# A change to a kernel

A Trainium2 kernel in raw Bass. Each change is traced through the code before it is run; then its result is given, and at the end why.

## The inputs

From the reference program:

~~~python
D_MODEL = 2048
BATCH = 1
SEQ = 256
DEPTH = 2
N_EVEN = (DEPTH + 1) // 2
N_ODD = DEPTH // 2
Q_BLOCK = 128
EPS = 1e-6
NEG_INF = -1e30
NSA_HEADS = 8
NSA_KV_HEADS = 2
NSA_GROUP = NSA_HEADS // NSA_KV_HEADS
NSA_HEAD_DIM = 128
CMP_LEN = 32
CMP_STRIDE = 16
CMP_HIDDEN = 256
SLC_LEN = 64
SLC_TOPN = 16
WINDOW = 512
MLA_HEADS = 8
MLA_Q_RANK = 512
MLA_KV_RANK = 512
MLA_NOPE = 128
MLA_ROPE = 64
MLA_V = 128
ROPE_THETA = 10000.0
FOX_HEADS = 16
FOX_HEAD_DIM = D_MODEL // FOX_HEADS
REL_BUCKETS = 32
REL_MAX_DIST = 4096
FFN_HIDDEN = ((8 * D_MODEL + 2) // 3 + 255) // 256 * 256
EVEN_SPLITS = (NSA_HEADS * NSA_HEAD_DIM, 3 * 2 * NSA_KV_HEADS * NSA_HEAD_DIM, 3 * NSA_HEADS,
               MLA_Q_RANK, MLA_KV_RANK, MLA_ROPE)
EVEN_IN = sum(EVEN_SPLITS)
EVEN_MIX = NSA_HEADS * NSA_HEAD_DIM + MLA_HEADS * MLA_V
FOX_SPLITS = (D_MODEL, D_MODEL, D_MODEL, FOX_HEADS, D_MODEL)
FOX_IN = sum(FOX_SPLITS)
kernel_name = 'hybrid_nsa_mla_fox_trunk'
~~~

The reference program's inputs, by name, type and shape:

~~~text
x: float32 [1, 256, 2048]
c: float32 [1, 2048]
positions: int32 [1, 256]
rel_bias: float32 [32, 8]
ada_w: float32 [2, 2048, 12288]
ada_b: float32 [2, 12288]
norm_mix: float32 [2, 2048]
norm_ffn: float32 [2, 2048]
ffn_w1: float32 [2, 2048, 5632]
ffn_w3: float32 [2, 2048, 5632]
ffn_w2: float32 [2, 5632, 2048]
even_w_in: float32 [1, 2048, 3672]
even_w_out: float32 [1, 2048, 2048]
nsa_gate_b: float32 [1, 24]
nsa_cmp_pos_k: float32 [1, 32, 128]
nsa_cmp_w1_k: float32 [1, 4096, 256]
nsa_cmp_w2_k: float32 [1, 256, 128]
nsa_cmp_pos_v: float32 [1, 32, 128]
nsa_cmp_w1_v: float32 [1, 4096, 256]
nsa_cmp_w2_v: float32 [1, 256, 128]
mla_q_norm: float32 [1, 512]
mla_w_uq: float32 [1, 512, 1536]
mla_kv_norm: float32 [1, 512]
mla_w_ukv: float32 [1, 512, 2048]
fox_w_in: float32 [1, 2048, 8208]
fox_w_out: float32 [1, 2048, 2048]
fox_f_b: float32 [1, 16]
fox_q_norm: float32 [1, 128]
fox_k_norm: float32 [1, 128]
final_norm: float32 [2048]
~~~

## The kernel

This version passes the check below. Parts that the changes do not touch are left out, as marked.

~~~python
from contextlib import ExitStack
import numpy as np
import concourse.bass as bass
import concourse.mybir as mybir
F32, F32R, BF16, I32 = mybir.dt.float32, mybir.dt.float32r, mybir.dt.bfloat16, mybir.dt.int32
ALU, ACT, AX = mybir.AluOpType, mybir.ActivationFunctionType, mybir.AxisListType
P, T, D, FF = 128, 256, 2048, 5632
KT = D // P
EPS, NEG = 1e-6, -1e30
RING = 4
SH1, SC1, G1, SH2, SC2, G2 = range(6)
GATES = ((0, G1), (0, G2), (1, G1), (1, G2))
# ... lines 13 to 18 left out
    for kt in range(a, b)]
# ... lines 20 to 24 left out
C_ID, C_UT, C_ONE, C_NEG, C_THR, C_INV, C_CM, C_CN = 0, 128, 256, 384, 512, 513, 545, 575
C_BLK, C_LEAD, C_STACK, C_GROUP = 605, 609, 611, 643
C_ALL = 647
V_C, V_MIX, V_FFN, V_QN, V_KVN, V_FQ, V_FK, V_PK = 0, 16, 48, 80, 84, 88, 89, 90
V_PV, V_ADA, V_RB, V_RBS, V_GB, V_FB = 122, 154, 346, 354, 362, 386
# ... lines 30 to 41 left out
    for tb in range(2):
# ... lines 43 to 68 left out
def laid_out(a):
# ... lines 70 to 74 left out
    return {
        "even_in": tiled(even, [512 * i + 24 * (i > 4) for i in range(7)], 512), "even_gates": tiled(gates, [0], 88, KT)[0, 0],
# ... lines 77 to 79 left out
        "fox_in": tiled(fox, [*range(0, 3 * D, 512), *range(3 * D + 16, 4 * D + 16, 512)], 512), "fox_f": tiled(fox, [3 * D], 16, KT)[0, 0],
        "fox_out": tiled(a["fox_w_out"][0], wide, 512),
        "ffn_1": up(a["ffn_w1"]), "ffn_3": up(a["ffn_w3"]), "ffn_2": np.stack([tiled(a["ffn_w2"][layer], wide, 512) for layer in range(2)]),
        "ada_open": np.stack([tiled(a["ada_w"][0], range(D * seg, D * seg + D, 512), 512) for seg in (SH1, SC1)])}
class Unit:
    def __init__(self, kind, s, n, w_before, a_before, r_before, src=None, nk=0, cols=0, kt0=0, vec=None, kt=0):
        self.kind, self.s, self.n, self.w_before, self.a_before, self.r_before = kind, s, n, w_before, a_before, r_before
        self.src, self.nk, self.cols, self.kt0, self.vec, self.kt = src, nk, cols, kt0, vec, kt
        if kind == "a":
            self.vec, self.kt = ADA_ORDER[n]
class Chunk:
    def __init__(self, name, i, units, buf, before):
        self.name, self.i, self.units, self.buf, self.before = name, i, units, buf, before
        self.w = [u for u in units if u.kind == "w"]
        self.key = (name, i)
class Signal:
    def __init__(self, sem, known):
        self.sem, self.known, self.noted, self.value = sem, known, {}, 0
    def tick(self, ins, key, by=1):
        ins.then_inc(self.sem, by)
        self.value += by
        self.noted[key] = self.value
# ... lines 102 to 106 left out
class Plan:
# ... lines 108 to 110 left out
        self.kinds = []
    def unit(self, kind, **kw):
        u = Unit(kind, self.s, {"w": self.w, "a": self.a, "r": self.r}[kind], self.w, self.a, self.r, **kw)
        self.s += 1
        self.w += kind == "w"
        self.a += kind == "a"
# ... lines 117 to 127 stand in the diff
        c = Chunk(name, i, units, buf, self.last[buf])
        self.last[buf] = c.key
        return c
class Up:
    def __init__(self, plan, layer, part, first, n, ada):
        self.vec = ADA_ORDER[plan.a][0] if ada else None
        assert not ada or ADA_ORDER[plan.a][1] == 0
        self.layer, self.first, self.n, self.ada = layer, first, n, ada
        self.key = ("up", layer, part)
        self.peel = int(part == 0)
        self.na = 4 if ada else 0
        self.s0, self.w0, self.a0, self.before = plan.s, plan.w, plan.a, list(plan.last)
        self.first_units = []
        self.pattern = []
        for j in range(8):
            self.pattern.append(("w", j))
            if ada and j >= 4:
                self.pattern.append(("a", j - 4))
        assert len(self.pattern) % RING == 0
        assert plan.kinds[-RING:] == ["w"] * RING
        for i in range(n):
            for kind, j in self.pattern:
                u = plan.unit(kind, nk=4, cols=512)
                if i == 0 and kind == "w" and j < 2:
                    self.first_units.append(u)
        plan.last = [self.key + ("gate",), self.key + ("up",), None]
    def at(self, kind, j):
        return self.pattern.index((kind, j))
class Machine:
    def __init__(self, nc, t, ctx, known):
        self.nc, self.known, self.signals = nc, known, {}
        self.ctx = ctx
        def sb(name, shape, dt=F32):
            return ctx.enter_context(nc.sbuf_tensor(name, shape, dt))
        def overlay(*groups):
            size, made = 0, []
            for group in groups:
                with ExitStack() as one:
                    made.append([one.enter_context(nc.sbuf_tensor(n, s, d)) for n, s, d in group])
# ... lines 167 to 171 left out
        self.RAW = sb("RAW", [P, RING, 2048])
        self.WHI = sb("WHI", [P, 2, 2048], F32R)
        (self.WLO,), (_, self.BF) = overlay(
            [("WLO", [P, 2, 2048], F32R)],
            [("BF_ROOM", [P, 2048], F32), ("BF", [P, 2, 32, 32], F32)])
        ((self.AHI, self.ALO), (_, self.XG), (self.O, self.KN, self.RP, self.KRO, self.HCT, self.KCT, self.VCN)) = overlay(
            [("AHI", [P, KT, T], F32R), ("ALO", [P, KT, T], F32R)],
            [("XG_ROOM", [P, KT, T], F32), ("XG", [P, KT, T], F32)],
            [("O", [P, 16, T], F32), ("KN", [P, 8, T], F32), ("RP", [P, 2, 8, 64], F32), ("KRO", [P, 2, P], F32),
             ("HCT", [P, 2, 2, 30], F32), ("KCT", [P, 32], F32), ("VCN", [P, 2, P], F32)])
        (self.GHI, self.GLO), (self.PRO,), (self.XT, self.CQH, self.CQL), (_, self.QN), (self.KT_F, self.V_F) = overlay(
            [("GHI", [P, KT, T], F32R), ("GLO", [P, KT, T], F32R)],
            [("PRO", [P, RING, 2048], F32)],
            [("XT", [P, 16, T], F32), ("CQH", [P, 8, T], F32R), ("CQL", [P, 8, T], F32R)],
            [("XT_ROOM", [P, 8, T], F32), ("QN", [P, 8, T], F32)],
            [("KT_F", [P, 16, T], F32), ("V_F", [P, 4, 2, 512], F32)])
# ... lines 188 to 198 left out
        self.TF = sb("TF", [P, 4, T])
        (self.L, self.PT), (_, self.WTL) = overlay(
            [("L", [P, 2, 2, 384], F32), ("PT", [P, 2, 2, 384], F32)],
            [("WTL_ROOM", [P, 1024], F32), ("WTL", [P, 2048], F32R)])
        self.WTH = self.AHI[:, 8:16, :].rearrange("p k t -> p (k t)")
        self.CON = sb("CON", [P, C_ALL])
# ... lines 205 to 207 left out
        self.VC = sb("VC", [P, V_ALL])
# ... lines 209 to 237 left out
        self.GK = self.PT[0:88, 1, 0, 0:T]
# ... lines 239 to 248 left out
        self.PS = ctx.enter_context(nc.psum_tensor("PS", [P, 8, 512], F32))
        self.ID, self.UT, self.ONE = (self.CON[:, c:c + P] for c in (C_ID, C_UT, C_ONE))
        self.pro_full = [ctx.enter_context(nc.semaphore(f"pro_full{i}")) for i in range(RING)]
        self.raw_full = [ctx.enter_context(nc.semaphore(f"raw_full{i}")) for i in range(RING)]
# ... lines 253 to 264 left out
    def half(self, bank=7):
        return self.PS[:, bank, :].rearrange("p (j t) -> p j t", t=T)
    def eo_half(self, e):
        return self.half(2 if e < 2 else 7)
    def acc(self, buf):
        return self.PS[:, 2 * buf:2 * buf + 2, :]
    def tps(self, k):
        return self.PS[:, 4 + 2 * k:6 + 2 * k, :].rearrange("p a (b t) -> p (a b) t", t=T)
    def x_turned(self, g):
        return self.PS[:, 2 * (g % 2):2 * (g % 2) + 2, :].rearrange("p a (b t) -> p (a b) t", t=T)
    def scaled_rows(self, g):
        return (self.ST, self.S2)[g % 2][:].rearrange("p a (b t) -> p (a b) t", t=T)
    def rows_key(self, c, tb):
        return c.key if tb else (c.key, 0)
    def adder(self, vec):
        return self.ACC2 if vec == ADA_APART else self.ACC
    def make_plan(self, t):
        plan = self.plan = Plan()
        def rows(w, n, per=4):
            return [(w[k], per, n, per * k) for k in range(w.shape[0])]
        self.prologue, self.scales = [], []
        opening = [[], [], []]
        def scale_unit(g, i):
            self.scales.append(plan.unit("r", vec=(0, SC1), kt=4 * i, kt0=512 * g))
            self.prologue += [self.scales[-1], ("shift", g, i)]
        def weight_unit(c, g):
            src, nk, cols, kt0 = rows(t["even_in"][c], 512)[g]
            opening[c].append(plan.unit("w", src=src, nk=nk, cols=cols, kt0=kt0))
            self.prologue.append(opening[c][-1])
        for g in range(4):
            for i in range(3):
                scale_unit(g, i)
            weight_unit(0, g)
            scale_unit(g, 3)
# ... lines 299 to 311 stand in the diff
        for n, count in enumerate((1, 1, 1, 2, 1, 2, 1, 1)):
            src, nk, cols, kt0 = rows(t["even_out"][n % 2], 512)[n // 2]
            early[n % 2].append(plan.unit("w", src=src, nk=nk, cols=cols, kt0=kt0))
            self.out_ada.append([plan.unit("a") for _ in range(count)])
            self.out_order += [early[n % 2][-1]] + self.out_ada[-1]
        self.even_out = [plan.chunk("out0", i, rows(t["even_out"][i], 512), (0, 0, 4, 0)[i], early=early[i] if i < 2 else ()) for i in range(4)]
        def ffn(layer, ada_up, ada_down):
            parts = []
            for k, (first, n) in enumerate(((0, 4), (4, 4), (8, 3))):
                up = Up(plan, layer, k, first, n, ada_up[k])
                down = []
                for i in range(4):
                    ws = [(t["ffn_2"][layer, i, first + c], 4, 512, 4 * ((c + 1) % n)) for c in range(n)]
                    down.append(plan.chunk(f"down{layer}{k}", i, ws, ada_down[k][i]))
                parts.append((up, down))
# ... lines 327 to 330 left out
        self.fox_at = {kp: s for s, kp in enumerate(self.fox_kind)}
        first = [[], []]
        for g in range(4):
            for s in range(2):
                src, nk, cols, kt0 = rows(t["fox_in"][4 * s], 512)[g]
                first[s].append(plan.unit("w", src=src, nk=nk, cols=cols, kt0=kt0))
        self.fox_in = []
        for s, (kind, part) in enumerate(self.fox_kind):
            weights = [(t["fox_f"], KT, 16, 0)] if kind == "f" else rows(t["fox_in"][4 * "qkv".index(kind) + part], 512)
            self.fox_in.append(plan.chunk("fox", s, weights, 1, buf=2 if kind == "f" else s % 2 if s < 2 else (s + 1) % 2, early=first[s] if s < 2 else ()))
        self.fox_first = sorted(self.fox_in[0].w + self.fox_in[1].w, key=lambda u: u.s)
        self.fox_g = [plan.chunk("fox_g", i, rows(t["fox_in"][12 + i], 512), (3, 2, 3, 2)[i], buf=i % 2) for i in range(4)]
        self.fox_out = [plan.chunk("out1", i, rows(t["fox_out"][i], 512), (3, 3, 3, 0)[i], buf=i % 2) for i in range(4)]
        during = {("fox", 4): 0, ("fox", 5): 1, ("fox", 7): 2, ("fox", 8): 3, ("fox", 10): 4, ("fox", 11): 5, ("fox_g", 0): 6, ("fox_g", 1): 7}
        self.pair_in = {key: 12 + p for key, p in during.items()}
        self.ffns.append(ffn(1, (True, False, False), (none, none, none)))
        assert plan.a == len(ADA_ORDER) and plan.r == KT + 8
# ... lines 348 to 363 left out
        for layer in range(2):
# ... lines 365 to 395 left out
        if key in (("even_in", 5), ("even_in", 6)):
            return ("tf_ready", key)
        if key[0] in ("eo", "up", "fox_g"):
# ... lines 399 to 410 left out
def sync_program(block, nc, t, out, m):
    @block.sync
    def _(sp):
        kinds = m.plan.kinds
        def load(u):
            if u.s >= RING:
                if kinds[u.s - RING] == "r":
                    sp.wait_ge(m["row_used"].sem, u.r_before - sum(k == "r" for k in kinds[u.s - RING + 1:u.s]))
                elif kinds[u.s - RING] == "w":
                    sp.wait_ge(m["lo_ready"].sem, u.w_before - sum(k == "w" for k in kinds[u.s - RING + 1:u.s]))
                else:
                    sp.wait_ge(m["ada_used"].sem, u.a_before - sum(k == "a" for k in kinds[u.s - RING + 1:u.s]))
            slot, full = u.s % RING, m.raw_full[u.s % RING]
            if u.src is None:
                (layer, seg), kt = u.vec, u.kt
                if u.kind == "r":
                    sp.dma_start(m.RAW[:, slot, :], t["ada_open"][seg, u.kt0 // 512, kt // 4]).then_inc(full, 16)
                    return
                sp.dma_start(m.RAW[:, slot, :], t["ada_w"][layer][P * kt:P * kt + P, D * seg:D * seg + D]).then_inc(full, 16)
                return
            sp.dma_start(m.w_view(m.RAW, u), u.src).then_inc(full, 16)
        def load_chunks(chunks):
            for c in chunks:
                for u in c.units:
                    load(u)
        def load_up(up):
            w1, w3 = t["ffn_1"][up.layer], t["ffn_3"][up.layer]
            layer, seg = up.vec or (0, 0)
            def turn(i, first):
                for j, (kind, n) in enumerate(up.pattern):
                    held, k = up.pattern[j - RING]
                    ago = j < RING
                    if first and ago:
                        sp.wait_ge(m["lo_ready"].sem, up.w0 - (RING - 1 - j))
                    elif held == "w":
                        sp.wait_ge(m["lo_ready"].sem, i * 8 + (up.w0 + k + 1 - 8 * ago))
                    else:
                        sp.wait_ge(m["ada_used"].sem, i * 4 + (up.a0 + k + 1 - 4 * ago))
                    slot = (up.s0 + j) % RING
                    if kind == "a":
                        at = slice(P * n, P * n + P) if first else bass.ds(i * (4 * P) + P * n, P)
                        sp.dma_start(m.RAW[:, slot, :], t["ada_w"][layer][at, D * seg:D * seg + D]).then_inc(m.raw_full[slot], 16)
                    else:
                        at = slice(P * up.first, P * up.first + P) if first else bass.ds(i * P + P * up.first, P)
                        of = m.first_turn[n] if first and up.peel else n
                        sp.dma_start(m.RAW[:, slot, :], (w1 if of < 4 else w3)[of % 4][at, :]).then_inc(m.raw_full[slot], 16)
            turn(0, True)
            with sp.Fori(1, up.n) as i:
                turn(i, False)
        def load_shift(g, i):
            n = 4 * g + i
# ... lines 462 to 467 stand in the diff
        for n, u in enumerate(m.prologue):
            if isinstance(u, tuple):
# ... lines 470 to 480 stand in the diff
                    m["w2c_full"].tick(sp.dma_start(m.W2C[:, i], t[name][0].rearrange("(k p) n -> p k n", p=P)), "all", 16)
        load_chunks(m.mla_in)
        for u in m.out_order:
            load(u)
        load_chunks(m.even_out[2:])
        for up, down in m.ffns[0]:
            load_up(up)
            load_chunks(down)
        for u in sorted(m.fox_in[0].units + m.fox_in[1].units, key=lambda u: u.s):
            load(u)
        load_chunks(m.fox_in[2:])
        load_chunks(m.fox_g + m.fox_out)
        for up, down in m.ffns[1]:
            load_up(up)
            load_chunks(down)
        for tb in range(2):
            for half, name in enumerate(("result", "result_act")):
                cols = slice(1024 * half, 1024 * half + 1024)
                sp.wait_ge(m[name].sem, m[name].at(tb))
                m["stored"].tick(sp.dma_start(out[0, P * tb:P * tb + P, cols], m.X[:, tb, cols]), "all", 16)
        sp.wait_ge(m["stored"].sem, m["stored"].at("all"))
def gpsimd_program(block, nc, t, out, m):
    @block.gpsimd
    def _(pool):
        def wait(name, key):
            pool.wait_ge(m[name].sem, m[name].at(key))
        last_use = [("columns", 3), ("y_added", ("out0", 3)), ("y_added", ("down02", 3)), ("y_added", ("out1", 3))]
        for k, (layer, seg) in enumerate(GATES):
            wait(*last_use[k])
            for q in range(4):
                row = t["ada_b"][layer:layer + 1, D * seg + 512 * q:D * seg + 512 * q + 512]
                m["grow_bias"].tick(pool.dma_start(m.GSUM[32 * q:32 * q + 32, :], row.to_broadcast([32, 512])), k, 16)
# ... lines 513 to 522 left out
def scalar_program(block, nc, t, out, m):
    @block.scalar
    def _(act):
        A = nc.scalar.activation
        def wait(name, key):
            act.wait_ge(m[name].sem, m[name].at(key))
        prepared = set()
        def hi(u):
# ... lines 531 to 533 left out
            act.wait_ge(m.raw_full[u.s % RING], 16 * (u.s // RING + 1))
# ... lines 535 to 538 left out
            A(m.w_view(m.WHI, u), m.w_view(m.RAW, u), ACT.Copy).then_inc(m["hi_ready"].sem, 1)
# ... lines 540 to 545 left out
        def split_hi(key, dst, src):
            m["hi_split"].tick(A(dst, src, ACT.Copy), key)
# ... lines 548 to 590 left out
        def keep_x(n, i):
# ... lines 592 to 596 left out
            for j in range(4):
                kt = 4 * i + j
# ... lines 599 to 607 left out
        def highs(n, g, tb=None):
# ... lines 609 to 611 left out
            wait("tf_ready", ("norm", n, g, tb))
            for j in range(4):
                kt = 4 * g + j
# ... lines 615 to 631 left out
        for tb in range(2):
            m["x_full"].tick(act.dma_start(m.X[:, tb, :], t["x"][0, P * tb:P * tb + P, :]), "all", 16)
        wait("vec_full", 0)
        m["silu_done"].tick(A(m.COND[:], m.VC[:, V_C:V_C + KT], ACT.Silu), "cond")
# ... lines 636 to 639 left out
        def row_kept(g):
            wait("shift_used", 4 * g + 3)
            m["row_kept"].tick(A(m.ROWS, m.PS[:, 6, :], ACT.Copy), g)
        def opened(g):
            wait("gs_ready", ("open", g))
            for kt in range(4 * g, 4 * g + 4):
                m["hi_split"].tick(A(m.AHI[:, kt, :], m.XG[:, kt, :], ACT.Identity, scale=m.GS[:, 0, kt:kt + 1], bias=m.SHM[:, 0, kt:kt + 1]), ("norm", 0, kt))
        c0, c1, c2 = m.even_in[:3]
# ... lines 648 to 655 left out
        def even_first(c):
            if c.i == 7:
                wait("gates_in", c.key)
# ... lines 659 to 661 left out
            if c.i < 5:
                wait(*(("bias_sum", 5) if c.i < 2 else ("t_done", ("even_in", 0 if c.i == 2 else c.i - 1))))
                m["st_copied"].tick(A(m.S2[:] if c.i == 1 else m.ST[:], m.acc(c.buf), ACT.Copy), c.key)
                if c.i >= 3:
                    m["nv_ready"].tick(A(m.NV[:, c.i - 3], m.acc(c.buf)[:, :, 256:512], ACT.Copy), c.key)
# ... lines 667 to 675 stand in the diff
            if c.i == 4 and j == 3:
                wait("ang_ready", 0)
                m["trig_ready"].tick(A(m.SIN[:], m.ANG[:, 0:2, :], ACT.Sin), 0)
                m["trig_ready"].tick(A(m.COS[:], m.ANG[:, 2:4, :], ACT.Sin), 0)
        run(m.even_in[3:], even_first, even_second, between=even_between)
# ... lines 681 to 695 left out
        def selected_kept(p):
            h0, b = m.pairs[p][1], p % 2
            wait("rc_ready", p)
            wait("pv_done", p)
            for j in range(4):
                m["o_kept"].tick(A(m.O[:, h0 + j // 2, P * (j % 2):P * (j % 2) + P], m.PS[:, m.value_bank(p), P * j:P * j + P], ACT.Copy,
# ... lines 702 to 707 stand in the diff
                hi(m.mla_in[0].w[0])
            turned(p)
        wait("t_done", ("even_in", 6))
        act.wait_ge(m["row_used"].sem, m.cmp_in[1][-1].n + 1)
        m["st_copied"].tick(A(m.ST[:, :, 0:256], m.PS[:, 0, :].rearrange("p (i n) -> p i n", i=2), ACT.Copy), ("cmp", 1))
        def mla_evict(i):
# ... lines 714 to 716 left out
            heads = m.acc(c.buf)[:, :, 0:c.w[0].cols].rearrange("p b (h n) -> p b h n", h=2)
            m["st_copied"].tick(A(m.ST[:, :, 0:T].rearrange("p b (h n) -> p b h n", h=2), heads[:, :, :, 0:P], ACT.Copy), c.key)
            dst, h = (m.RP, 2 * i) if i < 4 else (m.MV, 2 * (i - 4))
            m["heads_kept"].tick(A(dst[:, :, h:h + 2, :], heads[:, :, :, P:], ACT.Copy), c.key)
        def mla_keep(i):
            wait("t_done", ("mla", i))
            dst, h = (m.QN, 2 * i) if i < 4 else (m.KN, 2 * (i - 4))
            m["qk_kept"].tick(A(dst[:, h:h + 2, :], m.half(), ACT.Copy), ("mla", i))
        def rope_keep(r):
            wait("t_done", ("rope", r))
            n = (2, 2, 1)[r]
            if r == 0:
                for j in range(2):
                    half = slice(64 * j, 64 * j + 64)
                    A(m.QRK[half, 5 * j, :], m.PS[half, 6, 0:T], ACT.Copy)
            skip = int(r == 0)
            src = m.PS[:, 6, T * skip:T * n].rearrange("p (j t) -> p j t", t=T)
# ... lines 734 to 737 left out
        def eo_high(e):
            wait("t_done", ("eo", e))
            split_hi(("eo", e), m.GHI[:, 2 * e:2 * e + 2, :], m.eo_half(e))
# ... lines 741 to 810 left out
        def ffn(parts, key, then, come, norm_in):
            for k, (up, down) in enumerate(parts):
# ... lines 813 to 816 left out
                def hi_at(i, j, apart=False):
                    s = up.at("w", j) if j < 8 else per
                    act.wait_ge(m.raw_full[(up.s0 + s) % RING], i * (16 * per // RING) + 16 * ((up.s0 + s) // RING + 1))
                    act.wait_ge(m["w_used"].sem, up.w0 if apart else i * 8 + (up.w0 + j - 1))
                    A(m.WHI[:, (up.w0 + j) % 2, :], m.RAW[:, (up.s0 + s) % RING, :], ACT.Copy).then_inc(m["hi_ready"].sem, 1)
# ... lines 822 to 925 left out
        units = m.fox_first
# ... lines 927 to 941 left out
        for tb in range(2):
# ... lines 943 to 946 left out
def tensor_program(block, nc, t, out, m):
    @block.tensor
    def _(pe):
        mm, turn = nc.tensor.matmul, nc.tensor.transpose
        def wait(name, key):
            pe.wait_ge(m[name].sem, m[name].at(key))
        def product(u_n, nk, cols, stat, dst, first, last, rows=(0, 1), between=None, at=2, apart=False):
# ... lines 954 to 979 left out
        def unit(c, j, stat, ready, rows=(0, 1)):
            u = c.w[j]
            if j == 0 and c.before:
                wait(*m.freed_by(c.before))
            if ready:
                wait(*ready)
            pe.wait_ge(m["lo_ready"].sem, u.n + 1)
            if c.key in (("even_in", 7), ("fox", m.fox_at["f", 0])):
                turned_product(u, stat, m.acc(c.buf)[0:u.cols, 0, 0:T], j == 0, j == len(c.w) - 1).then_inc(m["w_used"].sem, 1)
                return
            ins = product(u.n, u.nk, u.cols, stat, lambda tb: m.acc(c.buf)[0:P if len(rows) == 2 else 30, tb, 0:u.cols],
                          j == 0, j == len(c.w) - 1, rows)
            ins.then_inc(m["w_used"].sem, 1)
        def finish(v, blocks=range(KT)):
            if v in GATES:
                vector_rows(v)
                return
            pe.wait_ge(m["ada_used"].sem, ADA_DONE[v])
            acc = m.adder(v)
            bank = m.sum_bank(v)
            for j in blocks:
                ins = mm(m.PS[:, bank, j:j + P], acc[:, P * j:P * j + P], m.ONE, start=True, stop=True)
            m["ada_sum"].tick(ins, (v, 3))
# ... lines 1003 to 1015 left out
        def batch(key, blocks, k=0, st=True):
# ... lines 1017 to 1028 left out
        def staged(key, starts, k=0, tile=None):
# ... lines 1030 to 1092 left out
        def opening_unit(c, j, ks=range(4)):
# ... lines 1094 to 1098 left out
            for k in ks:
                kt = u.kt0 + k
                wait("lo_split", ("norm", 0, kt))
# ... lines 1102 to 1109 left out
        def run(chunks, stat, ready, after=lambda c: None, rows=(0, 1), between=lambda c, j: None):
# ... lines 1111 to 1157 left out
        def mod_rows(g, i):
            u, n = m.scales[4 * g + i], 4 * g + i
            pe.wait_ge(m.raw_full[u.s % RING], 16 * (u.s // RING + 1))
# ... lines 1161 to 1165 left out
            pe.wait_ge(m.pro_full[n % RING], 16 * (n // RING + 1))
# ... lines 1167 to 1208 left out
        for c in (c0, c1, c2):
            opening_unit(c, 3)
        def even_after(c):
            if c.i < 7:
                staged(c.key, (0, P) if c.i in (3, 4) else range(0, 512, P), int(c.i < 3), m.S2 if c.i == 1 else m.ST)
# ... lines 1214 to 1219 stand in the diff
            pe.wait_ge(m.raw_full[u.s % RING], 16 * (u.s // RING + 1))
            for k in range(u.nk):
                g = 32 * (k % 4)
                ins = mm(m.PS[g:g + 32, 0, 256 * i:256 * i + 256], m.BF[:, i, u.kt0 + k, :], m.RAW[:, u.s % RING, 256 * k:256 * k + 256],
                         start=u.kt0 + k < 4, stop=u.kt0 + k >= 28)
            m["row_used"].tick(ins, u.n)
        def scores(p):
# ... lines 1227 to 1229 left out
            for j in range(2):
                h = h0 + j
                bank = m.PS[:, m.score_bank(p) + j, :]
                for tb in range(2):
# ... lines 1234 to 1237 left out
                    else:
                        q, k, extra = m.XT[:, h, qs], m.XT[:, (12 if name == "sel" else 14) + h // 4, 0:n], None
# ... lines 1240 to 1243 left out
        def turn_p(p):
# ... lines 1245 to 1247 left out
            for j in range(2):
                for s in range(3):
                    ins = turn(m.PS[:, m.turn_bank(p) + j, P * s:P * s + P], m.L[:, p % 2, j, P * s:P * s + P], m.ID)
            m["p_turned"].tick(ins, p)
        def values(p):
# ... lines 1253 to 1257 left out
            for j in range(2):
# ... lines 1259 to 1262 left out
                    g = h // 4
                    v = [m.NV[:, name == "win", s, P * g:P * g + P] for s in range(2)]
                pt = m.PT[:, p % 2, j, :]
                mm(bank[:, 256 * j:256 * j + P], pt[:, 0:P], v[0], start=True, stop=True)
                o = bank[:, 256 * j + P:256 * j + 256]
# ... lines 1268 to 1284 stand in the diff
            if p:
                values(p - 1)
            if p == 3:
                wait("cmp_b", 1)
            if p < 7:
# ... lines 1290 to 1295 stand in the diff
            c = m.mla_in[i]
            if i == 1:
                wait("st_copied", ("cmp", 1))
                wait("o_ready", 7)
            unit(c, 0, halves(m.CQH, m.CQL, 0 if i < 4 else 4), ("lo_split", ("even_in", 5 if i < 4 else 6)))
        def mla_turn(i):
# ... lines 1302 to 1304 left out
            for j in range(2):
                for tb in range(2):
                    ins = turn(m.half()[:, j, P * tb:P * tb + P], m.ST[:, tb, P * j:P * j + P], m.ID)
            m["t_done"].tick(ins, ("mla", i))
        def rope_turn(r):
# ... lines 1310 to 1313 left out
            for j in range((2, 2, 1)[r]):
                for tb in range(2):
                    pair = 2 * r + j - 1
                    src = flat(m.RR[:, tb, 2 * pair:2 * pair + 2, :]) if pair >= 0 else m.KRO[:, tb, :]
                    ins = turn(m.PS[:, 6, T * j + P * tb:T * j + P * tb + P], src, m.ID)
            m["t_done"].tick(ins, ("rope", r))
        def cmp_turn(tb):
# ... lines 1321 to 1323 left out
            for h in range(8):
                at = 15 * (8 * tb + h)
                ins = turn(m.PS[0:15, 4 + h // 4, P * (h % 4):P * (h % 4) + P], m.L[:, 0, 0, at:at + 15], m.ID)
            m["cmp_turned"].tick(ins, tb)
        def cmp_values(half):
            if half:
# ... lines 1330 to 1352 left out
        for tb in range(2):
# ... lines 1354 to 1389 left out
        def out_unit(i, j, half, within=lambda: None):
# ... lines 1391 to 1393 left out
            wait("lo_split", ("eo", 2 * j + half))
# ... lines 1395 to 1451 left out
        def ffn(parts, come, n_norm):
            for k, (up, down) in enumerate(parts):
# ... lines 1454 to 1460 left out
                def hidden(i, first):
                    for j in range(8):
                        buf, g = divmod(m.first_turn[j] if first else j, 4)
# ... lines 1464 to 1562 left out
        def fox_after(c):
            if c.key[0] == "fox_g" or c.key[0] == "fox" and m.fox_kind[c.i][0] in "qk":
                if c.key == ("fox_g", 0):
                    wait("gate_summed", GATES.index((1, G1)))
# ... lines 1567 to 1588 left out
        def fox_opening():
            q, k, f = m.fox_in[:3]
            for j, u in enumerate(m.fox_first):
# ... lines 1592 to 1594 left out
                if c is q and g:
# ... lines 1596 to 1602 left out
                product(u.n, 4, 512, halves(m.AHI, m.ALO, u.kt0), lambda tb: m.acc(c.buf)[:, tb, :], g == 0, g == 3).then_inc(m["w_used"].sem, 1)
            unit(f, 0, halves(m.AHI, m.ALO, 0), None)
# ... lines 1605 to 1608 left out
def vector_program(block, nc, t, out, m):
    @block.vector
    def _(dve):
        V = nc.vector
        TS, TT, STT = V.tensor_scalar, V.tensor_tensor, V.scalar_tensor_tensor
        def wait(name, key):
            dve.wait_ge(m[name].sem, m[name].at(key))
        def link(ins):
            s = m["dve_step"]
            s.tick(ins, "any")
            dve.wait_ge(s.sem, s.value)
        prepared = set()
        def lo(u):
            if u.s in prepared:
                return
            prepared.add(u.s)
            dve.wait_ge(m["hi_ready"].sem, u.n + 1)
            if u.n >= 2 and u.n not in m.apart_free and u.n not in m.beside_ring:
                dve.wait_ge(m["w_used"].sem, m.buffer_used(u))
# ... lines 1628 to 1635 stand in the diff
                TS(acc[:], raw, m.COND[:, 0:1], None, ALU.mult).then_inc(m["ada_used"].sem, 1)
            else:
                dve.wait_ge(m["ada_used"].sem, u.n)
                STT(out=acc[:], in0=raw, scalar=m.COND[:, kt:kt + 1], in1=acc[:], op0=ALU.mult, op1=ALU.add).then_inc(m["ada_used"].sem, 1)
        def finish(v):
            layer, seg = v
            n = 2 * layer + (seg >= SH2)
            if v in GATES:
                wait("grow_bias", GATES.index(v))
                wait("ada_sum", (v, 3))
                m["gate_summed"].tick(TT(m.GSUM, m.PS[:, 6, :], m.GSUM, ALU.add), GATES.index(v))
                return
            wait(*(("columns_done", v) if v in m.in_rows.values() else ("ada_sum", (v, 3))))
            modulate(layer, seg, n, m.PS[:, m.sum_bank(v), 0:KT])
        def modulate(layer, seg, n, total):
            bias = m.VC[:, V_ADA + 96 * layer + KT * seg:V_ADA + 96 * layer + KT * seg + KT]
            if seg in (SH1, SH2):
                m["sum_read"].tick(TT(m.SHM[:, n, :], total, bias, ALU.add), (layer, seg))
# ... lines 1654 to 1656 left out
            else:
                gain = m.VC[:, (V_MIX if seg == SC1 else V_FFN) + KT * layer:][:, 0:KT]
                m["sum_read"].tick(TT(m.MD[:], total, bias, ALU.add), (layer, seg))
# ... lines 1660 to 1664 left out
        def run(chunks, first=lambda c: None, second=lambda c: None, then=(), between=lambda c, j: None, last=None, before=None):
            for i, c in enumerate(chunks):
                seen = 0
                for u in c.units:
                    if u.kind == "a":
# ... lines 1670 to 1675 stand in the diff
                    out = c.key[0] in m.norm_of
                    if out and c.i and seen == 1:
                        first(chunks[i - 1] if i else before)
                    if seen == (4 if c.key in m.in_rows else 1) and c.key in m.finish_at:
                        finish(m.finish_at[c.key])
# ... lines 1681 to 1695 left out
        def mean(key, n, size):
            s = slice(0, n)
            wait("sq_summed" if key[0] == "fox" else "ss_ready", key)
            if size == D:
# ... lines 1700 to 1719 left out
        for a, (src, rest) in enumerate(((m.DL, m.DL2), (m.DL2, m.DL3), (m.DL3, None))):
# ... lines 1721 to 1752 left out
        def modulated(kt):
            if kt >= 4:
                wait("lo_split", ("norm", 0, kt - 4))
            m["tf_ready"].tick(TS(m.TF[:, kt % 4, :], m.XG[:, kt, :], m.GS[:, 0, kt:kt + 1], m.SHM[:, 0, kt:kt + 1], ALU.mult, ALU.add), ("norm", 0, kt))
        def opened(g):
# ... lines 1758 to 1767 left out
            for kt in range(4 * g, 4 * g + 4):
                if kt % 4 < 3:
                    modulated(kt + 1)
                wait("tf_ready", ("norm", 0, kt))
# ... lines 1772 to 1785 left out
        inverse_root(("norm", 0), 2, D)
        for tb in range(2):
# ... lines 1788 to 1791 left out
        link(V.tensor_copy(m.RSP, m.PS[:, 5, 0:T]))
# ... lines 1793 to 1799 left out
        c0, c1, c2 = m.even_in[:3]
# ... lines 1801 to 1803 left out
        for g in range(1, 4):
            if g == 1:
                steps(4)
                steps(5)
                keep_bias(4)
            lo(c2.w[g - 1])
            if g == 1:
                keep_bias(5)
# ... lines 1812 to 1818 stand in the diff
                m["gk_kept"].tick(V.tensor_copy(m.GK, m.acc(c.buf)[0:88, 0, 0:T]), c.key)
            elif c.i >= 5:
                inverse_root(c.key, 2, 512)
                wait("t_done", m.before_batch[c.key])
                for tb in range(2):
                    m["st_ready"].tick(TS(m.ST[:, tb, :], m.acc(c.buf)[:, tb, :], m.RS[:, 3, tb:tb + 1], None, ALU.mult), c.key)
        def bias_masked():
            dve.wait_ge(m["bias_kept"].sem, m["bias_kept"].value)
            after = m.CON[:, C_NEG:C_NEG + P].unsqueeze(1).to_broadcast([P, 8, P])
# ... lines 1828 to 1844 stand in the diff
        def even_second(c):
            if c.i == 7:
                return
            wait("t_done", c.key)
            if c.i < 3:
                m["t_read"].tick(V.tensor_copy(m.XT[:, 4 * c.i:4 * c.i + 4, :], m.tps(1)), c.key)
            elif c.i < 5:
                at = 12 + 2 * (c.i - 3)
                m["t_read"].tick(V.tensor_copy(m.XT[:, at:at + 2, :], m.tps(0)[:, 0:2, :]), c.key)
            else:
                at, gain = 4 * (c.i - 5), (V_QN, V_KVN)[c.i - 5]
                for j in range(4):
                    m["tf_ready"].tick(TS(m.TF[:, j, :], m.tps(0)[:, j, :], m.VC[:, gain + j:gain + j + 1], None, ALU.mult), c.key)
                dve.wait_ge(m["tf_ready"].sem, m["tf_ready"].value)
                if c.i == 5:
                    latent_low(c)
        def even_between(c, j):
            if c.i == 3 and j:
                even_second(m.even_in[j - 1])
            if c.i == 4 and j == 1:
# ... lines 1865 to 1872 stand in the diff
            name, h0 = m.pairs[p]
            b = p % 2
            wait("qk_done", p)
            if p >= 2:
                wait("p_turned", p - 2)
            bank = m.score_bank(p)
            src, dst = m.PS[:, bank:bank + 2, 0:384], m.L[:, b]
            if name == "mla":
                TS(dst[:, :, P:T], src[:, :, P:T], MLA_SCALE, None, ALU.mult)
                after = m.CON[:, C_NEG:C_NEG + P].unsqueeze(1).to_broadcast([P, 2, P])
                for at in (0, T):
                    ins = STT(out=dst[:, :, at:at + P], in0=src[:, :, at:at + P], scalar=MLA_SCALE, in1=after, op0=ALU.mult, op1=ALU.add)
            elif name == "fox":
                for j in range(2):
                    for tb in range(2):
                        cols = slice(P, 3 * P) if tb else slice(0, P)
                        ins = TS(dst[:, j, cols], m.PS[:, 4 + j, cols], FOX_SCALE, m.CUM[:, tb, 0, h0 + j:h0 + j + 1], ALU.mult, ALU.add)
            else:
                ins = STT(out=dst, in0=src, scalar=NSA_SCALE, in1=m.BIAS[:, h0:h0 + 2, :], op0=ALU.mult, op1=ALU.add)
            m["l_ready"].tick(ins, p)
            dve.wait_ge(m["l_ready"].sem, m["l_ready"].value)
            V.tensor_reduce(m.MX[:, b, 0:4:2], m.L[:, b, :, 0:128], AX.X, ALU.max)
            link(V.tensor_reduce(m.MX[:, b, 1:4:2], m.L[:, b, :, 128:384], AX.X, ALU.max))
            m["nm_ready"].tick(TS(m.NM[:, b, :], m.MX[:, b, :], -1.0, None, ALU.mult), p)
# ... lines 1897 to 1908 left out
        def outputs(p):
# ... lines 1910 to 1914 left out
            if name == "win":
# ... lines 1916 to 1918 left out
                for j in range(4):
                    o, by = m.O[:, h0 + j // 2, P * (j % 2):P * (j % 2) + P], m.RC[:, b, j:j + 1]
                    m["o_ready"].tick(STT(out=o, in0=ps[:, P * j:P * j + P], scalar=by, in1=o, op0=ALU.mult, op1=ALU.add), p)
            else:
                wait("pv_done", p)
# ... lines 1924 to 1942 stand in the diff
        dve.wait_ge(m["row_used"].sem, m.cmp_in[1][-1].n + 1)
        lo(mla[0])
        shares(7)
        outputs(7)
        lc = m.L[:, 0, 0, 0:240]
# ... lines 1948 to 1954 left out
        for u in mla_ada[0]:
            ada(u)
# ... lines 1957 to 1960 left out
        for u in mla_ada[1]:
            ada(u)
        wait("cmp_qk", 0)
        link(STT(out=lc, in0=m.PS[:, 4, 0:240], scalar=NSA_SCALE, in1=bc, op0=ALU.mult, op1=ALU.add))
        def cmp_mask(at):
            return m.CON[:, at:at + 30].rearrange("p (b n) -> p b n", b=2).unsqueeze(2).to_broadcast([P, 2, 8, 15])
        def spread(col):
            return col.unsqueeze(2).to_broadcast([P, 16, 15])
# ... lines 1969 to 1971 left out
        for u in mla_ada[2]:
            ada(u)
# ... lines 1974 to 1981 left out
        def cmp_add(half):
            wait("cmp_pv", half)
# ... lines 1984 to 2091 left out
        def scale_rows(n, g, tb=None):
# ... lines 2093 to 2101 left out
            by = m.PS[:, 4 + tbs[0]:5 + tbs[-1], 0:P].unsqueeze(1).to_broadcast([P, 4, len(tbs), P])
            ins = TT(out, m.XG[:, 4 * g:4 * g + 4, cols].rearrange(split, t=P), by, ALU.mult)
            m["tf_ready"].tick(ins, ("norm", n, g, tb))
        def lows(n, g, tb=None):
            cols = slice(0, T) if tb is None else slice(P * tb, P * tb + P)
            for j in range(4):
                kt = 4 * g + j
# ... lines 2109 to 2137 left out
        def ffn(parts, then, come, norm_in):
            for k, (up, down) in enumerate(parts):
# ... lines 2140 to 2143 left out
                def clear(up):
                    if up.ada:
                        wait("ada_sum", (ADA_BEFORE[up.vec], 3))
                        link(V.memset(m.ACC[:], 0.0))
                per = len(up.pattern)
                def lo_at(i, s, j, apart=False):
                    dve.wait_ge(m["hi_ready"].sem, i * 8 + (up.w0 + j + 1))
                    dve.wait_ge(m["w_used"].sem, up.w0 if apart else i * 8 + (up.w0 + j - 1))
                    TT(m.WLO[:, (up.w0 + j) % 2, :], m.RAW[:, (up.s0 + s) % RING, :], m.WHI[:, (up.w0 + j) % 2, :].bitcast(F32), ALU.subtract).then_inc(m["lo_ready"].sem, 1)
                def hidden(i, first):
                    for s, (kind, j) in list(enumerate(up.pattern))[1:] + [(per, ("w", 8))]:
                        slot, full = (up.s0 + s) % RING, 16 * ((up.s0 + s) // RING + 1)
                        if kind == "a":
                            if first and j == 0:
                                clear(up)
                            dve.wait_ge(m.raw_full[slot], i * (16 * per // RING) + full)
# ... lines 2160 to 2306 left out
        units = m.fox_first
# ... lines 2308 to 2324 left out
        for tb in range(2):
# ... lines 2326 to 2350 left out
    for _ in range(2):
# ... lines 2352 to 2355 left out
~~~

## The check

Each version is built for the chip and then run in the instruction-level simulator with its race detector on. The run must end, and the outputs must be finite and agree with the reference within bounds. A version can fail by a data race, a semaphore race, a deadlock, NaN or inf, wrong values, a read of memory that it has not written, or a refusal by the build. The simulator fills memory that was never written with NaN and refuses most reads of bytes that still belong to an earlier tile. The race detector takes semaphore waits and drains, with what follows from them, as order. Queue order serves between TensorE's matmuls and transposes, except in the row-tile case below; on another engine it does not order a compute instruction's write after an earlier compute instruction's read, whatever the distance. It also counts as data races, when nothing orders them, two engines on one PSUM bank and 32-partition quadrant, reads included; two matmuls from different row tiles of one tiling mode into one bank and quadrant; and two Pool instructions in which different Q7 cores both read or both write the same 16 partitions, the cores being counted from each operand's start partition. A wait on an engine's compute instruction covers its earlier compute instructions. Most reads of SBUF or PSUM bytes last written under another tensor's name are refused, padding included.

## Change 1, to the kernel above

~~~diff
--- before.py
+++ after.py
@@ -117,11 +117,15 @@
         self.r += kind == "r"
         self.kinds.append(kind)
         return u
-    def chunk(self, name, i, weights, ada=0, buf=None, early=()):
+    def apart(self):
+        u = Unit("a", None, self.a, self.w, self.a, self.r)
+        self.a += 1
+        return u
+    def chunk(self, name, i, weights, ada=0, buf=None, early=(), by=None):
         units, done = [], 0
         for j, (src, nk, cols, kt0) in enumerate(weights):
             units.append(early[j] if j < len(early) else self.unit("w", src=src, nk=nk, cols=cols, kt0=kt0))
-            while done < ada * (j + 1) // len(weights):
+            while done < (by[j] if by else ada * (j + 1) // len(weights)):
                 units.append(self.unit("a"))
                 done += 1
         buf = i % 2 if buf is None else buf
@@ -299,13 +303,15 @@
             weight_unit(1, g)
             weight_unit(2, g)
         self.even_in = [plan.chunk("even_in", i, rows(t["even_in"][i], 512), buf=i, early=opening[i]) for i in range(3)]
-        self.even_in += [plan.chunk("even_in", i, rows(t["even_in"][i], 512), 4, buf=(i + 1) % 2) for i in range(3, 7)]
+        self.pro_ada = [plan.apart() for _ in range(RING)]
+        self.even_in += [plan.chunk("even_in", i, rows(t["even_in"][i], 512), (4, 4, 4, 3)[i - 3], buf=(i + 1) % 2, by=(0, 1, 2, 4) if i == 3 else None) for i in range(3, 7)]
         self.even_in.append(plan.chunk("even_in", 7, [(t["even_gates"], KT, 88, 0)], buf=0))
         self.cmp_in, self.nsa_ada = [[], []], []
         for i in range(2):
             for src, nk, cols, kt0 in rows(t["cmp_in"][i], 256, per=8):
                 self.cmp_in[i].append(plan.unit("r", src=src, nk=nk, cols=cols, kt0=kt0))
-                self.nsa_ada.append(plan.unit("a"))
+                if len(self.nsa_ada) < 5:
+                    self.nsa_ada.append(plan.unit("a"))
         self.mla_in = ([plan.chunk("mla", i, rows(t["mla_q"][i], 384), 1, buf=(i + 1) % 2) for i in range(4)]
                        + [plan.chunk("mla", 4 + i, rows(t["mla_kv"][i], 512), (2, 2, 1, 1)[i], buf=(i + 1) % 2) for i in range(4)])
         early, self.out_ada, self.out_order = [[], []], [], []
@@ -462,6 +468,11 @@
             if n >= RING:
                 wait("shift_used", n - RING)
             sp.dma_start(m.PRO[:, n % RING, :], t["ada_open"][SH1, g, i]).then_inc(m.pro_full[n % RING], 16)
+        def load_apart(n):
+            u, full = m.pro_ada[n], m.pro_full[n]
+            (layer, seg), kt = u.vec, u.kt
+            wait("shift_used", KT - RING + n)
+            sp.dma_start(m.PRO[:, n, :], t["ada_w"][layer][P * kt:P * kt + P, D * seg:D * seg + D]).then_inc(full, 16)
         def wait(name, key):
             sp.wait_ge(m[name].sem, m[name].at(key))
         m["vec_full"].tick(sp.dma_start(m.VC[:], t["vectors"][:, :]), 0, 16)
@@ -470,11 +481,21 @@
                 load_shift(*u[1:])
             else:
                 load(u)
-        load_chunks(m.even_in[3:])
+        load_apart(0)
+        load_apart(1)
+        load(m.even_in[3].units[0])
+        load_apart(2)
+        load(m.even_in[3].units[1])
+        load(m.even_in[3].units[2])
+        load_apart(3)
+        for u in m.even_in[3].units[3:]:
+            load(u)
+        load_chunks(m.even_in[4:])
         cmp_units = m.cmp_in[0] + m.cmp_in[1]
-        for n, (u, a) in enumerate(zip(cmp_units, m.nsa_ada)):
+        for n, u in enumerate(cmp_units):
             load(u)
-            load(a)
+            if n < len(m.nsa_ada):
+                load(m.nsa_ada[n])
             if n == 1:
                 wait("ss_ready", ("even_in", 6))
                 for i, name in enumerate(("nsa_cmp_w2_k", "nsa_cmp_w2_v")):
@@ -667,9 +688,11 @@
             else:
                 squares(c.key, lambda tb: m.acc(c.buf)[:, tb, :], lambda tb: m.S2[:, tb, :])
         def even_second(c):
-            if c.i in (5, 6):
-                wait("tf_ready", c.key)
-                split_hi(c.key, m.CQH[:, 4 * (c.i - 5):4 * (c.i - 5) + 4, :], m.TF[:])
+            if c.i == 5:
+                latent_high(c)
+        def latent_high(c):
+            wait("tf_ready", c.key)
+            split_hi(c.key, m.CQH[:, 4 * (c.i - 5):4 * (c.i - 5) + 4, :], m.TF[:])
         def even_between(c, j):
             if c.i == 3 and j < 3:
                 even_first(m.even_in[j])
@@ -702,6 +725,8 @@
                                    scale=m.RC[:, b, j:j + 1]), p)
         for p in range(8):
             exps(p)
+            if p == 0:
+                latent_high(m.even_in[6])
             if 1 <= p <= 4:
                 selected_kept(p - 1)
             if p == 7:
@@ -1214,6 +1239,8 @@
         def even_between(c, j):
             if c.i == 3 and j < 3:
                 even_after(m.even_in[j])
+            if c.i == 5 and j == 3:
+                finish((0, G1))
         run(m.even_in[3:], lambda c, u: halves(m.AHI, m.ALO, u.kt0), lambda c, j: None, even_after, between=even_between)
         def cmp_unit(n):
             i, u = n // 4, m.cmp_in[n // 4][n % 4]
@@ -1268,17 +1295,15 @@
                 mm(o, pt[:, P:2 * P], v[0], start=True, stop=False)
                 ins = mm(o, pt[:, 2 * P:3 * P], v[1], start=False, stop=True)
             m["pv_done"].tick(ins, p)
+        wait("gk_kept", ("even_in", 7))
+        for tb in range(2):
+            ins = turn(m.PS[:, 7, P * tb:P * tb + 88], m.GK[:, P * tb:P * tb + P], m.CON[0:88, C_ID:C_ID + 88])
+        m["gk_turned"].tick(ins, 0)
         wait(*m.freed_by(("even_in", 6)))
         scores(0)
-        finish((0, G1))
-        wait("gk_kept", ("even_in", 7))
-        wait("tf_ready", ("even_in", 6))
-        for tb in range(2):
-            ins = turn(m.PS[:, 4, P * tb:P * tb + 88], m.GK[:, P * tb:P * tb + P], m.CON[0:88, C_ID:C_ID + 88])
-        m["gk_turned"].tick(ins, 0)
         wait("cmp_b", 0)
         cmp_unit(0)
-        wait("gates_in", ("even_in", 7))
+        wait("tf_ready", ("even_in", 6))
         for p in range(8):
             if p < 7:
                 scores(p + 1)
@@ -1290,6 +1315,7 @@
                 cmp_unit(p + 1)
             if p == 0:
                 wait("gate_summed", GATES.index((0, G1)))
+                wait("gates_in", ("even_in", 7))
             turn_p(p)
         values(7)
         def mla_unit(i):
@@ -1628,8 +1654,13 @@
             TT(m.w_view(m.WLO, u), m.w_view(m.RAW, u), m.w_view(m.WHI, u).bitcast(F32), ALU.subtract).then_inc(m["lo_ready"].sem, 1)
         def ada(u):
             v, kt, acc = u.vec, u.kt, m.adder(u.vec)
-            dve.wait_ge(m.raw_full[u.s % RING], 16 * (u.s // RING + 1))
-            raw = m.RAW[:, u.s % RING, :]
+            if u in m.pro_ada:
+                n = m.pro_ada.index(u)
+                dve.wait_ge(m.pro_full[n], 16 * (KT // RING + 1))
+                raw = m.PRO[:, n, :]
+            else:
+                dve.wait_ge(m.raw_full[u.s % RING], 16 * (u.s // RING + 1))
+                raw = m.RAW[:, u.s % RING, :]
             if kt == 0:
                 if v in ADA_BEFORE:
                     wait("ada_sum", (ADA_BEFORE[v], 3))
@@ -1670,6 +1701,8 @@
                         ada(u)
                         continue
                     lo(u)
+                    if u is m.even_in[3].w[0]:
+                        ada(m.pro_ada[3])
                     if len(c.w) == 1 and c is not chunks[-1]:
                         lo(chunks[i + 1].w[0])
                     seen += 1
@@ -1812,7 +1845,10 @@
             lo(c0.w[g])
             opened(g)
             lo(c1.w[g])
+        ada(m.pro_ada[0])
         lo(c2.w[3])
+        ada(m.pro_ada[1])
+        ada(m.pro_ada[2])
         def even_first(c):
             if c.i == 7:
                 chunk_done(c)
@@ -1828,17 +1864,17 @@
             for at in (0, T):
                 ins = TT(m.BIAS[:, :, at:at + P], m.BIAS[:, :, at:at + P], after, ALU.add)
             link(ins)
-        def blocks():
-            link(V.memset(m.BF[:, :, :, 30:32], 0.0))
-            for i in range(2):
-                at = (V_PK, V_PV)[i]
-                for g in range(2):
-                    for half in range(2):
-                        l0 = 16 * half
-                        src = m.XT[:, 8 + 2 * i + g, l0:l0 + 240].rearrange("p (n l) -> p l n", l=16)
-                        pos = m.VC[:, at + l0:at + l0 + 16].unsqueeze(2).to_broadcast([P, 16, 15])
-                        ins = TT(m.BF[:, i, l0:l0 + 16, 15 * g:15 * g + 15], src, pos, ALU.add)
-                        m["cmp_b"].tick(ins, i)
+        def blocks(i):
+            if i == 0:
+                link(V.memset(m.BF[:, :, :, 30:32], 0.0))
+            at = (V_PK, V_PV)[i]
+            for g in range(2):
+                for half in range(2):
+                    l0 = 16 * half
+                    src = m.XT[:, 8 + 2 * i + g, l0:l0 + 240].rearrange("p (n l) -> p l n", l=16)
+                    pos = m.VC[:, at + l0:at + l0 + 16].unsqueeze(2).to_broadcast([P, 16, 15])
+                    ins = TT(m.BF[:, i, l0:l0 + 16, 15 * g:15 * g + 15], src, pos, ALU.add)
+                    m["cmp_b"].tick(ins, i)
         def latent_low(c):
             at = 4 * (c.i - 5)
             split_lo(c.key, m.CQL[:, at:at + 4, :], m.TF[:], m.CQH[:, at:at + 4, :])
@@ -1865,8 +1901,10 @@
                 bias_masked()
             if c.i == 4 and j == 2:
                 angles()
+            if c.i == 6 and j == 0:
+                finish((0, G1))
             if c.i == 7:
-                blocks()
+                blocks(0)
                 even_first(c)
         run(m.even_in[3:], even_first, even_second, between=even_between, last=lambda c: None)
         def logits(p):
@@ -1924,19 +1962,20 @@
                 dst = m.QT_F[:, h0:h0 + 2, :] if name == "fox" else m.O[:, 8 + h0:10 + h0, :]
                 m["o_ready"].tick(TT(dst.rearrange("p h (b d) -> p (h b) d", b=2), ps.rearrange("p (a d) -> p a d", a=4),
                                      m.RC[:, b, :].unsqueeze(2).to_broadcast([P, 4, P]), ALU.mult), p)
-        finish((0, G1))
-        logits(0)
-        latent_low(m.even_in[6])
         wait("gk_turned", 0)
-        gk = m.PS[:, 4, 0:T].rearrange("p (b n) -> p b n", b=2)
+        gk = m.PS[:, 7, 0:T].rearrange("p (b n) -> p b n", b=2)
         V.tensor_copy(m.KRR[:], gk[:, :, 24:88])
         m["gates_in"].tick(TT(m.GATES[:], gk[:, :, 0:24], m.GB[:].unsqueeze(1).to_broadcast([P, 2, 24]), ALU.add), ("even_in", 7))
         for p in range(8):
-            if p:
-                logits(p)
+            logits(p)
+            if p == 0:
+                blocks(1)
+            if p == 1:
+                latent_low(m.even_in[6])
             if p:
                 shares(p - 1)
-            ada(m.nsa_ada[p])
+            if p < len(m.nsa_ada):
+                ada(m.nsa_ada[p])
             if p > 4:
                 outputs(p - 1)
         mla, mla_ada = [c.w[0] for c in m.mla_in], [[u for u in c.units if u.kind == "a"] for c in m.mla_in]
~~~

### Trace

1. Hunks in order.
   - Plan: `apart()` makes an "a" unit with `s=None` that advances only `plan.a`; `chunk` gains `by`.
   - Plan rows: four `pro_ada`; even_in 3..6 carry 4, 4, 4, 3 "a" units; `nsa_ada` stops at 5.
   - Sync: `load_apart` fills PRO slots 0..3 on `pro_full`; load order is rearranged; the compressed loop loads five "a".
   - Scalar: `latent_high` of chunk 6 moves after `exps(0)`.
   - Tensor: `finish((0, G1))` moves into chunk 5; the gate turn goes from bank 4 to bank 7, ahead of `scores(0)`; `tf_ready` and `gates_in` waits move.
   - Vector: `ada` reads PRO for apart units; three come before chunk 3 and one after its first `lo`; `blocks` is split; `finish((0, G1))` moves to chunk 6; `latent_low` of 6 moves to p=1; `logits(0)` comes after the gates.

2. Counts. Old: 4·4 + 8 = 24 "a" units. New: 4 + 15 + 5 = 24. Later numbers, `ADA_DONE` and `plan.a == len(ADA_ORDER)` are unmoved. The r count stays 16 + 8 = KT + 8. With 16 row blocks per vector, units 0..15 now end with chunk 5 (4+4+4+4).

3. Does the issue order match `u.n`? Chunk 3 with `by=(0, 1, 2, 4)` is w0, w1, a4, w2, a5, w3, a6, a7. The vector engine runs pro 0, 1, 2 before chunk 3 and pro 3 after `lo(w0)`, so a4 is fifth. `dve.wait_ge(m["ada_used"].sem, u.n)` then counts right. Sync's slot waits use `u.a_before`, which includes the four, as `ada_used` does. This closes.

4. PRO semaphore values. Shift loads n=0..15 give each slot four, 64. The apart load is the fifth: `16 * (KT // RING + 1)` = 80. `wait("shift_used", KT - RING + n)` is key 12+n, the last shift in slot n. The tensor engine has passed its wait for 64 and finished reading before the DMA starts, so each semaphore has one DMA in flight. The Trainium skill's DMA page warns about two DMAs sharing a semaphore in flight; that does not arise.

5. Does sync stall? Chunk 3's first three loads reuse the slots of c0.w[3], scale (3,3) and c1.w[3]. The vector engine runs `lo(c0.w[g])` and `lo(c1.w[g])` for g=3 before `ada(m.pro_ada[0])`, and the scale row is consumed by the prologue. `load_apart(2)` follows only units[0]; `load_apart(3)` follows units[2], which is a4 in c1.w[3]'s slot. Nothing ahead of either needs a later apart unit. `ada(m.pro_ada[3])` after `lo(w0)` needs no load beyond that. No cycle.

6. Overlay. PRO is 4 × 8 KiB over XT (16 KiB), CQH (8) and CQL (8): slots 0, 1 lie in XT, 2 in CQH, 3 in CQL. Can a vector write to XT race the earlier vector read of PRO, queue order not counting? The first XT write is `even_second(m.even_in[0])` in chunk 3 at j=1. Before it, ada 1 waited `ada_used` ≥ 1, ada 2 waited ≥ 2, ada 3 waited ≥ 3; slots 0, 1 and 2 are covered. Slot 3 is covered by a4's wait for 4, long before `latent_low` of chunk 5. The scalar write of CQH waits `tf_ready` from the vector engine, later than all four. Names: PRO is read only after DMA under PRO, and XT, CQH and CQL are written anew before reading. This closes.

7. Early ACC write. ACC's placement is left out. GSUM's first-use wait is `("columns", 3)`, on prologue work, and the shown overlays contain no ACC. The printed lines show no conflict. COND's first use in `ada` has no `silu_done` wait of its own; the prologue's modulation precedes it through `opened(g)`, but that chain is partly left out.

8. `finish((0, G1))` on the tensor engine at chunk 5, j=3 needs ada_used 16, whose last unit follows `lo(5.w3)`. That `lo` needs WLO's slot from two weights back, 5.w1, already multiplied. Hooks between `lo(5.w3)` and a15 are left out; nothing printed makes the vector engine wait there for work behind this finish.
   Bank 6 last held `tps(1)` of chunk 2 (banks 6, 7), read by `even_second` in chunk 3 at j=3. Waiting for a15 covers that read; `vector_rows` itself is left out, but it reads ACC. Chunks 3..6 use `tps(0)`, banks 4 and 5.

9. The vector finish at chunk 6 j=0 waits `ada_sum`, ticked without needing chunk 6. Unit a16 follows w1 of chunk 6 (3·2//4 = 1), after this finish, so reuse of ACC follows the sums. `grow_bias` 0 depends only on `columns` 3.

10. Gate turn in bank 7: output 88 columns at 0 and 128, input [88, 128], identity [88, 88], all as legal as in bank 4. Bank 7's former reader is chunk 2's `t_read`, covered by `gk_kept`. GK is written before `gk_kept`. `cmp_unit(0)` reuses bank 0 after `gk_kept`. Does anything touch bank 7 before the vector reads finish? `wait("gates_in", ...)` now precedes `turn_p(0)`. `scores(1)` precedes that wait, so its two-bank score pair must not contain 7; the score banks are left out, and it is likely that it does not. `values(0)` comes at p=1. The tick on GATES covers the KRR copy before it.

11. Banks 4 and 5: `scores(1)` may use them after chunk 6's `tps(0)`. The loop is preceded by `wait("tf_ready", ("even_in", 6))`. `gates_in` no longer needs to guard bank 4.

12. Ordering of gates and logits: the vector engine waits `gk_turned` before `logits(0)`; the tensor engine turns gates before `scores(0)` and needs only `gk_kept`, issued earlier. No cycle.
    Then `exps(0)` → `latent_high(6)` → `latent_low(6)` at p=1, after `logits(1)`. `scores(1)` waits only `tf_ready`. TF is still intact in the printed lines, as `logits` writes L, MX and NM; `shares(0)` comes after `latent_low`. `mla_unit(4)` waits `lo_split` of 6.

13. `blocks(1)`: BF sits over WLO slot 1. Chunk 7's weight is n=28, slot 0; n=29 is prepared after the last `row_used`. So nothing writes slot 1 between. Columns 30:32 of both halves are set in `blocks(0)`. Its inputs XT[10:12] come from chunk 2 and were covered by `link`. `cmp_b` reaches 4 for key 0 and 8 for key 1; the tensor engine waits key 1 at p=3 before `cmp_unit(4)`. Closed.

14. Compressed ring: r0 a r1 a r2 a r3 a r4 a r5 r6 r7. r5 takes r3's slot, r6 a3's, r7 r4's, first mla weight a4's. For r5 the wait is r_before minus one, equal to r3's count. `ada` runs for p<5 and sync loads `n < 5`. No cycle.

15. Forecast: no fault met. The riskiest new access is the PRO read aliased to XT, closed by ada's own `ada_used` waits, next the bank 7 turn, closed by `gates_in` before `turn_p(0)`. The left-out `run` hooks and ACC's placement hold the remaining risk; a pass is expected.

Verdict before the run: it passes the check (chance of passing: 77 in 100).

### Result

The version passed the check.

## Why change 1 passed

A near version deadlocked:

~~~text
DeadlockException: Deadlock detected!
simulate(): machine quiescent with 41 timeline(s) still parked — deadlock:
  core 0 I-13156: parked on SemWait { wait: SyncWait { sync_type: semaphore, id: 112, ant_name: Some("ada_used"), wait_mode: sem_ge_imm, wait_value: Some(4), wait_reg: None }, receive_overhead_ns: 7 }
  core 0 I-1486: parked on SemWait { wait: SyncWait { sync_type: semaphore, id: 120, ant_name: Some("gate_summed"), wait_mode: sem_ge_imm, wait_value: Some(1), wait_reg: None }, receive_overhead_ns: 8 }
[cut]
~~~

From that version to this one:

~~~diff
--- before.py
+++ after.py
@@ -122,9 +122,9 @@
         self.a += 1
         return u
-    def chunk(self, name, i, weights, ada=0, buf=None, early=()):
+    def chunk(self, name, i, weights, ada=0, buf=None, early=(), by=None):
         units, done = [], 0
         for j, (src, nk, cols, kt0) in enumerate(weights):
             units.append(early[j] if j < len(early) else self.unit("w", src=src, nk=nk, cols=cols, kt0=kt0))
-            while done < ada * (j + 1) // len(weights):
+            while done < (by[j] if by else ada * (j + 1) // len(weights)):
                 units.append(self.unit("a"))
                 done += 1
@@ -305,5 +305,5 @@
         self.even_in = [plan.chunk("even_in", i, rows(t["even_in"][i], 512), buf=i, early=opening[i]) for i in range(3)]
         self.pro_ada = [plan.apart() for _ in range(RING)]
-        self.even_in += [plan.chunk("even_in", i, rows(t["even_in"][i], 512), (4, 4, 4, 3)[i - 3], buf=(i + 1) % 2) for i in range(3, 7)]
+        self.even_in += [plan.chunk("even_in", i, rows(t["even_in"][i], 512), (4, 4, 4, 3)[i - 3], buf=(i + 1) % 2, by=(0, 1, 2, 4) if i == 3 else None) for i in range(3, 7)]
         self.even_in.append(plan.chunk("even_in", 7, [(t["even_gates"], KT, 88, 0)], buf=0))
         self.cmp_in, self.nsa_ada = [[], []], []
@@ -1702,6 +1702,6 @@
                         continue
                     lo(u)
-                    if c.key == ("even_in", 3) and u in c.w[:2]:
-                        ada(m.pro_ada[2 + c.w.index(u)])
+                    if u is m.even_in[3].w[0]:
+                        ada(m.pro_ada[3])
                     if len(c.w) == 1 and c is not chunks[-1]:
                         lo(chunks[i + 1].w[0])
@@ -1849,4 +1849,5 @@
         lo(c2.w[3])
         ada(m.pro_ada[1])
+        ada(m.pro_ada[2])
         def even_first(c):
             if c.i == 7:
~~~

The place most easily broken is the order of accumulations on the vector queue. For kt above 0, `ada` runs `dve.wait_ge(m["ada_used"].sem, u.n)`, and in these chunks only earlier `ada` calls on that queue raise `ada_used`. The call order must therefore follow `u.n`.

The near version used the default split, so chunk 3 was w0, a4, w1, a5, w2, a6, w3, a7. It ran `pro_ada[0]` and `pro_ada[1]` before the chunk, `pro_ada[2]` after w0 and `pro_ada[3]` only after w1. Unit a4 came directly after w0. It waited for 4 with 3 posted, and the fourth increment stood behind it on the same queue. The message shows this wait: `ada_used`, `wait_value: Some(4)`.

`gate_summed` at 1 is likely downstream. The vector engine's `finish((0, G1))` in chunk 6, which ticks it, is never reached; the message does not name that waiter's engine.

Here `ada(m.pro_ada[2])` precedes the chunk, `ada(m.pro_ada[3])` follows w0, and `by=(0, 1, 2, 4)` puts a4 after w1, so 4 is posted first. By the count, either the moved calls or the new split alone would satisfy a4's wait; not run. The rule comes from the code and the message.

On a chip. No chip run of this version is shown, and a pass in the simulator leaves that open.

The trace in hindsight. The forecast was right. Step 3 decided it: it lists w0, w1, a4, w2, a5, w3, a6, a7, finds four apart calls first, and matches a4's wait for 4. The pass settles, for the simulator, the doubts about left-out lines: ACC's placement and the COND chain in step 7, the `run` hooks and `vector_rows` in step 8, and the inference about score banks in step 10. Step 15 ranks the PRO overlay as riskiest; the near version's run shows that the `ada_used` order of step 3 was the place that broke.

To carry over. When units of a counted accumulation are issued from a second place, list the consumer's calls in queue order and check that each one's wait value has been posted by calls ahead of it on that queue.
